# A change to a kernel

A Trainium2 kernel in Tile. Each change is traced through the code before it is run; then its result is given, and at the end why.

## The inputs

From the reference program:

~~~python
D_MODEL = 1024
BATCH = 1
SEQ = 1024
DEPTH = 1
N_MEM = 256
SB_HEADS = 8
SB_HEAD_DIM = 64
SB_WIDTH = SB_HEADS * SB_HEAD_DIM
ML_HEADS = 4
ML_HEAD_DIM = 128
ML_WIDTH = ML_HEADS * ML_HEAD_DIM
ML_CONV = 4
ML_CHUNK = 128
XA_HEADS = 4
XA_HEAD_DIM = 128
XA_WIDTH = XA_HEADS * XA_HEAD_DIM
N_BRANCH = 3
D_FF = 2816
FF_CONV = 3
Q_BLOCK = 128
EPS = 1e-6
IN_SIZES = (SB_WIDTH, SB_WIDTH, SB_WIDTH, ML_WIDTH, ML_WIDTH, ML_WIDTH, ML_WIDTH,
            ML_HEADS, ML_HEADS, XA_WIDTH, N_BRANCH * D_MODEL)
IN_TOTAL = sum(IN_SIZES)
kernel_name = 'stickbreak_mlstm_memxattn_convffn_hybrid'
_drawn_inputs = setup_inputs
def setup_inputs(seed: int = 0) -> dict:
    key = jax.random.key(seed)
    ks = jax.random.split(key, 24)
    def nrm(k, shape, scale):
        return jax.random.normal(k, shape, jnp.float32) * scale
    def gain(k, shape):
        return 1.0 + 0.02 * jax.random.normal(k, shape, jnp.float32)
    return {
        'x': nrm(ks[0], (BATCH, SEQ, D_MODEL), 1.0),
        'mem': nrm(ks[1], (BATCH, N_MEM, D_MODEL), 1.0),
        'g_mix': gain(ks[2], (DEPTH, D_MODEL)),
        'w_in': nrm(ks[3], (DEPTH, D_MODEL, IN_TOTAL), D_MODEL ** -0.5),
        'ml_conv_w': nrm(ks[4], (DEPTH, ML_CONV, 2 * ML_WIDTH), ML_CONV ** -0.5),
        'ml_conv_b': nrm(ks[5], (DEPTH, 2 * ML_WIDTH), 0.01),
        'ml_b_i': nrm(ks[6], (DEPTH, ML_HEADS), 0.1),
        'ml_b_f': jnp.linspace(3.0, 6.0, ML_HEADS, dtype=jnp.float32)[None, :] + nrm(ks[7], (DEPTH, ML_HEADS), 0.1),
        'ml_g_out': gain(ks[8], (DEPTH, ML_HEADS, ML_HEAD_DIM)),
        'g_mem': gain(ks[9], (DEPTH, D_MODEL)),
        'w_mem_kv': nrm(ks[10], (DEPTH, D_MODEL, 2 * XA_WIDTH), D_MODEL ** -0.5),
        'xa_g_q': gain(ks[11], (DEPTH, XA_HEAD_DIM)),
        'xa_g_k': gain(ks[12], (DEPTH, XA_HEAD_DIM)),
        'w_sb_out': nrm(ks[13], (DEPTH, SB_WIDTH, D_MODEL), SB_WIDTH ** -0.5),
        'w_ml_out': nrm(ks[14], (DEPTH, ML_WIDTH, D_MODEL), ML_WIDTH ** -0.5),
        'w_xa_out': nrm(ks[15], (DEPTH, XA_WIDTH, D_MODEL), XA_WIDTH ** -0.5),
        'w_o': nrm(ks[16], (DEPTH, D_MODEL, D_MODEL), D_MODEL ** -0.5),
        'g_ffn': gain(ks[17], (DEPTH, D_MODEL)),
        'w_up': nrm(ks[18], (DEPTH, D_MODEL, 2 * D_FF), D_MODEL ** -0.5),
        'ff_conv_w': nrm(ks[19], (DEPTH, FF_CONV, 2 * D_FF), FF_CONV ** -0.5),
        'ff_conv_b': nrm(ks[20], (DEPTH, 2 * D_FF), 0.01),
        'w_down': nrm(ks[21], (DEPTH, D_FF, D_MODEL), D_FF ** -0.5),
    }
def setup_inputs(seed=0):
    import zlib
    import numpy as np
    out = dict(_drawn_inputs(seed))
    spreads = {}
    factors = {'g_mix': 4.01,
     'ml_conv_b': 64.0,
     'ml_b_i': 200.0,
     'ml_g_out': 96.2,
     'g_mem': 8.0,
     'xa_g_q': 8.0,
     'xa_g_k': 8.0,
     'g_ffn': 13.711,
     'ff_conv_b': 27.327}
    for name, (base, spread) in spreads.items():
        noise = np.random.default_rng([zlib.crc32(name.encode()), seed]).standard_normal(out[name].shape)
        drawn = base * np.exp(spread * noise) if base else spread * noise
        out[name] = __import__('jax').numpy.asarray(drawn.astype(out[name].dtype))
    for name, factor in factors.items():
        out[name] = (out[name] * factor).astype(out[name].dtype)
    return out
~~~

## The kernel

This version passes the check below. Parts that the changes do not touch are left out, as marked.

~~~python
import itertools
import math
from contextlib import ExitStack
import concourse.bass as bass
import concourse.tile as tile
from concourse import mybir
from concourse.masks import make_identity
from concourse._compat import with_exitstack
F32 = mybir.dt.float32
F32R = mybir.dt.float32r
AF = mybir.ActivationFunctionType
ALU = mybir.AluOpType
AX = mybir.AxisListType
PSUM = bass.MemoryType.PSUM
DRAM = bass.MemoryType.DRAM
P = 128
D = 1024
S = 1024
HALF = 512
KT = D // P
NMEM = 256
SBH, SBD = 8, 64
MLH, MLD = 4, 128
XAH, XAD = 4, 128
DFF = 2816
NF = DFF // P
NCH = S // P
EPS = 1e-6
NEG = -1.0
C_GMIX, C_GMEM, C_GFFN, C_CW, C_CB, C_GOUT, C_GQ, C_GK, C_FW, C_FB, C_BI, C_BF, C_END = (
    0, 8, 16, 24, 56, 64, 68, 69, 70, 202, 246, 247, 248)
T_SBQ, T_SBK, T_MLQ, T_MLK, T_MLO, T_XAQ, T_GATE = 0, 4, 8, 12, 16, 20, 24
@with_exitstack
def tile_hybrid_layer(ctx: ExitStack, tc: tile.TileContext, xT, memT, vecs, w_t, w_n, w_kv, w_if,
                      w_br, w_o, w_up, w_dn, outT):
    nc = tc.nc
    const = ctx.enter_context(tc.tile_pool(name="const", bufs=1))
    sb = ctx.enter_context(tc.tile_pool(name="sb", bufs=1))
    mx = ExitStack()
    mlp = mx.enter_context(tc.tile_pool(name="mlp", bufs=1))
    ps = ctx.enter_context(tc.tile_pool(name="ps", bufs=2, space=PSUM))
    px1 = ExitStack()
    psx = [px1.enter_context(tc.tile_pool(name="psx1", bufs=1, space=PSUM))]
    dr = ctx.enter_context(tc.tile_pool(name="dr", bufs=1, space=DRAM))
    uid = [0]
    def nm(s):
        uid[0] += 1
        return f"{s}_{uid[0]}"
    BUFS = {"h": 16, "pg": 16, "U": 5, "y": 2, "sx": 1, "raw": 2, "whi": 2, "wlo": 2, "hf": 4, "me": 2,
            "mw": 4, "sm": 22, "px": 2}
    late = [None]
    def T(shape, tag, dt=F32, bufs=None):
        pool = {"mw": mlp, "mst": mlp, "px": late[0], "sx": late[0]}.get(tag, sb)
        return pool.tile(shape, dt, tag=tag, name=nm(tag), bufs=bufs or BUFS[tag])
    def page(tag="pg", dt=F32):
        return T([P, S], tag, dt)
    def half(dt=F32):
        return T([P, HALF], "hf", dt)
    def wide():
        return T([P, S], "U")
    def two(tag):
        return psx[0].tile([P, 2, HALF], F32, tag=tag, name=nm("ps_" + tag), bufs=1)
    spare = {}
    def small(n, p=P):
        return T([p, n], "sm")
    def bank(tag):
        if tag in ("pj", "pv"):
            return ps.tile([P, HALF], F32, tag=tag, name=nm("ps_" + tag), bufs=2)
        if px1 is not None:
            if not spare.get(tag):
                t = two(tag)
                spare[tag] = [t[:, 1], t[:, 0]]
            return spare[tag].pop()
        return psx[0].tile([P, HALF], F32, tag=tag, name=nm("ps_" + tag), bufs=2)
    def dtile(shape, name):
        return dr.tile(shape, F32, tag=name, name=name)
    def hs(h):
        return slice(h * HALF, (h + 1) * HALF)
    def ts(t):
        return slice(t * P, (t + 1) * P)
    raw_id = T([P, P], "hf")
    make_identity(nc, raw_id)
    ident_r = const.tile([P, P], F32R, tag="ident", name="ident")
    nc.vector.tensor_copy(ident_r, raw_id)
    ident = ident_r.bitcast(F32)
    ones = const.tile([P, P], F32, tag="ones", name="ones")
    nc.vector.memset(ones, 1.0)
    ones_r = const.tile([P, 2], F32R, tag="ones_r", name="ones_r")
    nc.vector.tensor_copy(ones_r, ones[:, :2])
    nhalf = const.tile([P, 8], F32, tag="nhalf", name="nhalf")
    nc.vector.memset(nhalf, -0.5)
    vec = const.tile([P, C_END], F32, tag="vec", name="vec")
    def col(i, n=1):
        return vec[:, i:i + n]
    SOON = 40
    def split(src, hi, lo, eng=None):
        nc.scalar.activation(hi, src, AF.Copy)
        (eng or nc.vector).tensor_sub(lo, src, hi.bitcast(F32))
    def wsplit(src, tag=None, eng=None, raw=None):
        if raw is None:
            raw = T([P, S], "raw")
            nc.sync.dma_start(raw, src)
        hi = T([P, S], tag or "whi", F32R)
        lo = T([P, S], tag or "wlo", F32R)
        split(raw, hi, lo, eng)
        return hi, lo
    def mm3(out, lh, ll, rh, rl, start, stop, more=False):
        nc.tensor.matmul(out, lh, rh, start=start, stop=False, skip_group_check=more)
        nc.tensor.matmul(out, lh, rl, start=False, stop=False, skip_group_check=more)
        nc.tensor.matmul(out, ll, rh, start=False, stop=stop, skip_group_check=more)
    def rstd_cols(ps_cols, n, width):
        c = small(8)[:, :n]
        nc.vector.tensor_scalar(c, ps_cols, 1.0 / width, EPS, op0=ALU.mult, op1=ALU.add)
        r = small(8)[:, :n]
        nc.gpsimd.tensor_tensor(r, c, nhalf[:, :n], op=ALU.pow)
        return r
    def rstd(acc, n):
        nt = n // P
        pc = bank("tr")
        for t in range(nt):
            nc.tensor.matmul(pc[:, t:t + 1], acc[:, ts(t)], ones[:, :1], start=True, stop=True)
        return rstd_cols(pc[:, :nt], nt, D)
    def rstd_rows(acc, n):
        return spread(rstd(acc, n), n // P)
    def spread(r, nt):
        n = nt * P
        dg = half()
        for t in range(nt):
            nc.vector.tensor_scalar(dg[:, ts(t)], ident, r[:, t:t + 1], None, op0=ALU.mult)
        pb = bank("tr")
        nc.tensor.matmul(pb[:, :n], ones, dg[:, :n], start=True, stop=True)
        return pb[:, :n]
# ... lines 133 to 137 left out
    def mem_load(j):
        t = T([P, S], "y")
        mraw.append(t)
        nc.sync.dma_start(t.rearrange("p (k m) -> p k m", k=4), memT[4 * j:4 * j + 4].rearrange("k p m -> p k m"))
        for i in range(4):
            c = slice(i * NMEM, (i + 1) * NMEM)
            nc.scalar.activation(mg[j][:, c], t[:, c], AF.Copy, scale=col(C_GMEM + 4 * j + i))
    mtags = itertools.cycle(("raw", "whi", "wlo"))
    def mem_w(which, b):
        t = T([P, S], next(mtags))
        nc.sync.dma_start(t, w_kv[which, b])
        return t
    gqk = const.tile([P, 1], F32, tag="gqk", name="gqk")
    nc.vector.tensor_mul(gqk, col(C_GQ), col(C_GK))
    xkv_d = dtile([XAH, P, 2, NMEM], "xkv_d")
    def mem_stats():
        for t in mraw:
            nc.scalar.activation(t, t, AF.Square)
        a = mraw[0]
        nc.vector.tensor_add(a, a, mraw[1])
        for n in (512, 256):
            nc.vector.tensor_add(a[:, :n], a[:, :n], a[:, n:2 * n])
        pc = bank("tr")
        for t in range(2):
            nc.tensor.matmul(pc[:, t:t + 1], a[:, ts(t)], ones[:, :1], start=True, stop=True)
        return rstd_cols(pc[:, :2], 2, D)
    def mem_mm(pm, w, b):
        for m in range(2):
            for kk in range(2):
                k = 2 * b + kk
                c = slice((k % 4) * NMEM + m * P, (k % 4) * NMEM + (m + 1) * P)
                nc.tensor.matmul(pm[m], mg[k // 4][:, c], w[:, hs(kk)], start=(k == 0), stop=(k == KT - 1))
# ... lines 170 to 183 left out
    def mem_keys_out(kns):
        for m, kn in enumerate(kns):
            pt = bank("tr")
            for h in range(XAH):
                nc.tensor.transpose(pt[:, ts(h)], kn[:, ts(h)], ident)
            kt = half()
            nc.vector.tensor_scalar(kt, pt, gqk, None, op0=ALU.mult)
            nc.sync.dma_start(xkv_d[:, :, 0, ts(m)].rearrange("h p m -> p h m"), kt.rearrange("p (h m) -> p h m", h=XAH))
    def mem_values(pm, rm):
        for m in range(2):
            v = half()
            nc.scalar.activation(v, pm[m], AF.Copy, scale=rm[:, m:m + 1])
            nc.sync.dma_start(xkv_d[:, :, 1, ts(m)].rearrange("h p v -> p h v"), v.rearrange("p (h v) -> p h v", h=XAH))
# ... lines 197 to 199 left out
    def x_page(h, i):
        t = page()
        nc.sync.dma_start(t.rearrange("p (k r) -> p k r", k=2),
                          xT[2 * i:2 * i + 2, :, hs(h)].rearrange("k p r -> p k r"))
        return t
    def x_stats(xp):
        acc = []
        for i in range(4):
            sq = wide()
            nc.scalar.activation(sq, xp[i], AF.Square)
            acc.append(sq)
            if i:
                nc.vector.tensor_add(acc[0], acc[0], sq)
        a = acc[0][:, hs(0)]
        nc.vector.tensor_add(a, a, acc[0][:, hs(1)])
        return a
    def x_norm(h, xp, rows):
        for j in range(4):
            t = wide()
            for k in (2 * j, 2 * j + 1):
                u = t[:, hs(k % 2)]
                nc.vector.scalar_tensor_tensor(u, xp[j][:, hs(k % 2)], col(C_GMIX + k), rows, op0=ALU.mult, op1=ALU.mult)
                split(u, hh[k][:, hs(h)], hl[k][:, hs(h)])
            nc.sync.dma_start(hn_d[h, j], t)
# ... lines 224 to 238 left out
        src = wraw[:, :, 4 * g:4 * g + 4]
# ... lines 240 to 252 left out
    for b in range(1, 4):
        mem_mm(pv, wv[b], b)
    def proj(src, rh, rl, consume, halves=(1, 0), tag="pj"):
        wh, wl = wsplit(src)
        for h in halves:
            p = bank(tag() if callable(tag) else tag)
            for k in range(KT):
                mm3(p, wh[:, ts(k)], wl[:, ts(k)], rh[k][:, hs(h)], rl[k][:, hs(h)], k == 0, k == KT - 1)
            consume(h, p)
    def proj_in(i, consume):
        proj(w_t[i], hh, hl, consume)
    def proj_chunks(src, consume, halves=(1, 0)):
        with tc.high_priority(offset=SOON):
            wh, wl = wsplit(src)
        for h in halves:
            p = bank("pj")
            for k in range(KT):
                mm3(p, wh[:, ts(k)], wl[:, ts(k)], hh[k][:, hs(h)], hl[k][:, hs(h)], k == 0, k == KT - 1)
                if k in (1, 3, 5):
                    yield
            consume(h, p)
            yield
    def nat_chunks(which, consume, order=range(NCH - 1, -1, -1), ws=(), pauses=(3,)):
        with tc.high_priority(offset=SOON):
            ws = list(ws) + [wsplit(w_n[which, b], None if b < 2 or ws else "pg") for b in range(len(ws), 4)]
        for t in order:
            p = bank("pj")
            for k in range(KT):
                wh, wl = ws[k // 2]
                mm3(p, hh[k][:, ts(t)], hl[k][:, ts(t)], wh[:, hs(k % 2)], wl[:, hs(k % 2)],
                    k == 0, k == KT - 1)
                if k in pauses:
                    yield
            consume(t, p)
            yield
    def sb_qk(p):
        qs = [page(dt=F32R) for _ in range(2)]
        ks = [page(dt=F32R) for _ in range(2)]
        kz = [page(dt=F32R) for _ in range(2)]
        A, B = slice(0, 64), slice(64, 128)
        nc.gpsimd.memset(kz[0][B].bitcast(F32), 0.0)
        nc.gpsimd.memset(kz[1][A].bitcast(F32), 0.0)
        def eq(h, b):
            c = hs(h)
            nc.scalar.activation(qs[0][A, c], b[A], AF.Copy)
            nc.scalar.activation(qs[1][B, c], b[B], AF.Copy)
            nc.vector.tensor_sub(qs[0][B, c], b[A], qs[0][A, c].bitcast(F32))
            nc.vector.tensor_sub(qs[1][A, c], b[B], qs[1][B, c].bitcast(F32))
        def ek(h, b):
            c = hs(h)
            nc.scalar.activation(ks[0][A, c], b[A], AF.Copy)
            nc.scalar.activation(ks[1][B, c], b[B], AF.Copy)
            nc.scalar.activation(ks[0][B, c], b[A], AF.Copy)
            nc.scalar.activation(ks[1][A, c], b[B], AF.Copy)
            nc.vector.tensor_sub(kz[0][A, c], b[A], ks[0][A, c].bitcast(F32))
            nc.vector.tensor_sub(kz[1][B, c], b[B], ks[1][B, c].bitcast(F32))
        return (qs, ks, kz), lambda *a: itertools.chain(proj_chunks(w_t[T_SBQ + p], eq, *a),
                                                        proj_chunks(w_t[T_SBK + p], ek, *a))
    y_d = [dtile([4, P, S], f"y{b}_d") for b in range(3)]
    def store_y(b, j, h, src_ps):
        t = T([P, HALF], "me")
        nc.scalar.activation(t, src_ps, AF.Copy)
        nc.sync.dma_start(y_d[b][j, :, hs(h)], t)
    PIECES = [(rb, o) for rb in range(NCH - 1, -1, -1) for o in range(0, NCH - rb, 4)]
    carry = [None]
    acc_pv = [None]
    def sb_weights(p, st, rb, o):
# ... lines 320 to 323 left out
        for a in range(2):
            nc.tensor.matmul(z[:, a, :w], qs[a][:, ts(rb)], ks[a][:, c], start=True, stop=False)
            nc.tensor.matmul(z[:, a, :w], qs[a][:, ts(rb)], kz[a][:, c], start=False, stop=True)
        f, g = T([P, 2, HALF + 1], "U"), T([P, 2, HALF], "U")
        nc.scalar.activation(f[:, :, 1:w + 1], z[:, :, :w], AF.Sigmoid, scale=-0.125)
        nc.scalar.activation(g[:, :, :w], z[:, :, :w], AF.Sigmoid, scale=0.125)
        if o == 0:
            nc.gpsimd.memset(f[:, :, 0:1], 1.0)
            for t, fill in ((f[:, :, 1:P + 1], 1.0), (g[:, :, :P], 0.0)):
                nc.gpsimd.affine_select(out=t, in_=t, pattern=[[0, 2], [1, P]], compare_op=ALU.is_gt, fill=fill,
                                        base=0, channel_multiplier=-1)
        else:
            nc.vector.tensor_copy(f[:, :, 0:1], carry[0])
        for a in range(2):
            nc.vector.tensor_tensor_scan(f[:, a, 1:w + 1], f[:, a, 1:w + 1], f[:, a, 1:w + 1],
                                         1.0 if o == 0 else f[:, a, 0:1], op0=ALU.mult, op1=ALU.bypass)
        nc.vector.tensor_mul(g[:, :, :w], g[:, :, :w], f[:, :, 0:w])
        carry[0] = f[:, :, w:w + 1]
        return g
    def sb_turn(rb, o, g):
        m = min(4, NCH - rb - o)
        w = m * P
        pt = two("tr")
        for a in range(2):
            for j in range(m):
                nc.tensor.transpose(pt[:, a, ts(j)], g[:, a, ts(j)], ident)
        wt = T([P, 2, HALF], "y")
        nc.scalar.activation(wt[:, :, :w], pt[:, :, :w], AF.Copy)
        return wt
    def sb_apply(p, rb, o, wt):
        nb = NCH - rb
        m = min(4, nb - o)
        if rb % 4 == 3 and o == 0:
            acc_pv[0] = bank("pv")
        pv = acc_pv[0]
        for j in range(m):
            s = rb + o + j
            for a in range(2):
                nc.tensor.matmul(
                    pv[64 * a:64 * a + 64, ts(rb % 4)],
                    sbv[s // 2][:, s % 2, (2 * p + a) * 64:(2 * p + a + 1) * 64],
                    wt[:, a, ts(j)], start=(o + j == 0), stop=(o + j == nb - 1))
        if rb % 4 == 0 and o + 4 >= nb:
            store_y(0, p, rb // 4, pv)
    if_d = dtile([2, MLH, S], "if_d")
    def gates_if():
        for h in (1, 0):
            p = bank("pj")
            for k in range(KT):
                nc.tensor.matmul(p[:100], wif[:, k, :100], hh[k][:, hs(h)], start=(k == 0), stop=False)
                nc.tensor.matmul(p[:100], wif[:, k, :100], hl[k][:, hs(h)], start=False, stop=(k == KT - 1))
            for g in range(2):
                a, b = half(), half()
                nc.scalar.activation(a[:MLH], p[64 + 32 * g:68 + 32 * g], AF.Copy)
                nc.vector.scalar_tensor_tensor(b[:MLH], p[32 * g:32 * g + 4], vec[:MLH, C_BI + g:C_BI + g + 1],
                                               a[:MLH], op0=ALU.add, op1=ALU.add)
                nc.sync.dma_start(if_d[g, :, hs(h)], b[:MLH])
            yield
    st, chunks = sb_qk(0)
    early = []
    for b in range(2):
        raw = T([P, S], "y")
        nc.sync.dma_start(raw, w_n[0, b])
        early.append(wsplit(None, "pg", raw=raw))
    xp[0] = [x_page(0, i) for i in range(4)]
    for _ in chunks((1,)):
        pass
    sbv = {}
    def ev_sbv(t, p):
        if t % 2:
            sbv[t // 2] = T([P, 2, HALF], "pg")
        nc.scalar.activation(sbv[t // 2][:, t % 2, :], p, AF.Copy)
    gif = gates_if()
    next(gif)
    vals = nat_chunks(0, ev_sbv, ws=early)
    for _ in range(2):
        next(vals)
    a = x_stats(xp[0])
    for _ in range(1):
        next(vals)
    r = rstd(a, HALF)
    for _ in range(2):
        next(vals)
    x_norm(0, xp[0], spread(r, 4))
    for _ in range(3):
        next(vals)
    kn = mem_keys(pk, rm)
    mem_values(pv, rm)
    for _ in range(4):
        next(vals)
    mem_keys_out(kn)
    for _ in vals:
        pass
    for _ in itertools.chain(gif, chunks((0,))):
        pass
    R = NCH * MLH
    def suffix(cur, op, ring):
        s = 1
        while s < P:
            nxt = next(ring)
            nc.vector.tensor_tensor(nxt[:, :P - s], cur[:, :P - s], cur[:, s:], op=op)
            nc.vector.tensor_copy(nxt[:, P - s:], cur[:, P - s:])
            cur = nxt
            s *= 2
        return cur
    me_d = dtile([2, R, P], "me_d")
    cols = const.tile([P, 3, R], F32, tag="cols", name="cols")
    def gate_rows():
        boxes = [T([P, MLH, P], "mw") for _ in range(2)]
        gi, gf, e, u, lu, bcur, r6, r7 = (boxes[i // 4][:R, i % 4] for i in range(8))
        for g, t in ((0, gi), (1, gf)):
            nc.sync.dma_start(t, if_d[g].rearrange("h (c t) -> c h t", t=P))
        nc.scalar.activation(e, gf, AF.Abs)
        nc.scalar.activation(e, e, AF.Exp, scale=-1.0)
        nc.vector.tensor_scalar(u, e, 1.0, None, op0=ALU.add)
        nc.scalar.activation(lu, u, AF.Ln)
        nc.vector.scalar_tensor_tensor(e, u, 1.0, e, op0=ALU.subtract, op1=ALU.subtract)
        nc.vector.reciprocal(u, u)
        nc.vector.tensor_mul(e, e, u)
        nc.vector.tensor_sub(lu, lu, e)
        nc.vector.scalar_tensor_tensor(bcur, gf, 0.0, lu, op0=ALU.min, op1=ALU.subtract)
        bcum = suffix(bcur, ALU.add, itertools.cycle((r6, r7)))
        ga = gi
        nc.vector.tensor_sub(ga, gi, bcum)
        amax = suffix(ga, ALU.max, itertools.cycle((e, u)))
        bl_d = dtile([2, R], "bl_d")
        nc.sync.dma_start(bl_d[0].rearrange("(r o) -> r o", o=1), bcum[:, 0:1])
        nc.sync.dma_start(bl_d[1].rearrange("(r o) -> r o", o=1), amax[:, 0:1])
        yield
        last = wide()[:MLH, :16]
        for g in range(2):
            nc.sync.dma_start(last[:, 8 * g:8 * g + 8].rearrange("h (c o) -> h c o", o=1),
                              bl_d[g].rearrange("(c h o) -> h c o", h=MLH, o=1))
        mp = small(8, MLH)
        nc.gpsimd.memset(mp, 0.0)
        for c in range(NCH - 1, 0, -1):
            nc.gpsimd.tensor_scalar(mp[:, c - 1:c], mp[:, c:c + 1], last[:, 8 + c:9 + c], last[:, c:c + 1],
                                    op0=ALU.max, op1=ALU.add)
        mp_d = dtile([NCH, MLH], "mp_d")
        nc.sync.dma_start(mp_d.rearrange("c (h o) -> h c o", o=1), mp.rearrange("h (c o) -> h c o", o=1))
        yield
        mprev = small(1, R)
        nc.sync.dma_start(mprev, mp_d.rearrange("c (h o) -> (c h) o", o=1))
        gm, ge, gw, gfl = gf, lu, bcur, u
        nc.gpsimd.tensor_scalar(gm, amax, mprev, -1.0, op0=ALU.max, op1=ALU.mult)
        nc.scalar.activation(ge, gm, AF.Exp, bias=mprev)
        nc.scalar.activation(gw, ga, AF.Exp, bias=gm[:, 0:1])
        nc.gpsimd.tensor_sub(gfl, gm, bcum)
        nc.scalar.activation(gfl, gfl, AF.Exp)
        nc.sync.dma_start(me_d[0], gm)
        nc.sync.dma_start(me_d[1], ge)
        yield
        pt = bank("tr")
        for i, t in enumerate((ga, gw, gfl)):
            nc.tensor.transpose(pt[:, i * R:(i + 1) * R], t, ident[:R, :R])
        nc.scalar.activation(cols.rearrange("p a r -> p (a r)"), pt[:, :3 * R], AF.Copy)
        yield
    rows_step = gate_rows()
    v_d = dtile([NCH, P, HALF], "v_d")
    def ev_v(t, p):
        v = half()
        nc.scalar.activation(v, p, AF.Copy)
        nc.sync.dma_start(v_d[t], v)
    weights, turned = [], []
    def turn_next():
        p, rb, o, g = weights.pop(0)
        turned.append((p, rb, o, sb_turn(rb, o, g)))
    def apply_two():
        for _ in range(2):
            sb_apply(*turned.pop(0))
    for p in range(4):
        now = st
        if p < 3:
            st, chunks = sb_qk(p + 1)
            chunks = chunks()
        else:
            chunks = nat_chunks(1, ev_v, [0, 1, 2, 3, 7, 6, 5, 4], pauses=(1, 3, 5))
        for n, (rb, o) in enumerate(PIECES):
            g = sb_weights(p, now, rb, o)
            if len(turned) == 2:
                apply_two()
            if len(weights) == 2:
                turn_next()
            weights.append((p, rb, o, g))
            for _ in range(1 if n % 2 == 0 or n in (1, 3) else 2):
                next(chunks, None)
            if (p, n) == (0, 2):
                next(rows_step)
        if p < 3:
            for _ in chunks:
                pass
    apply_two()
    turn_next()
    next(chunks)
    next(chunks)
    turn_next()
    next(chunks)
    next(chunks)
    apply_two()
    spare.clear()
    px1.close()
    px1 = None
    psx[0] = ctx.enter_context(tc.tile_pool(name="psx2", bufs=2, space=PSUM))
    gate_d = dtile([3 * KT, P, S], "gate_d")
    def gate_out(i, h, src, dst):
        nc.scalar.activation(dst, src, AF.Tanh, scale=0.5)
        nc.sync.dma_start(gate_d[i, :, hs(h)], dst)
    cyc = [0, 0, 0, 0]
    LONG, SHORT = ["pj", "tr"], ["pv", "z"]
    RAWS = [itertools.chain(("raw", "raw", "pg"), itertools.repeat("raw")), itertools.repeat("pg")]
    def turn(i, tags):
        cyc[i] += 1
        return tags[cyc[i] % len(tags)]
    def pair(tag):
        t = T([P, 2, HALF], tag, F32R)
        return t[:, 0], t[:, 1]
    def quarter(tag):
        return [pair(tag) for _ in range(4)]
    def qring(src, soon=SOON):
        t = pair(turn(0, ("whi", "wlo")))
        with tc.high_priority(offset=soon):
            split(src, *t)
        return t
    def prod(p, a, b, start=True):
        for k in range(4):
            mm3(p, a[0][:, ts(k)], a[1][:, ts(k)], *b[k], start and k == 0, k == 3, not start)
    def halves(src, tag):
        if tag == "me":
            t = [T([P, HALF], tag) for _ in range(2)]
            for i in range(2):
                nc.sync.dma_start(t[i], src[:, hs(i)])
            return t
        r = T([P, S], tag)
        nc.sync.dma_start(r, src)
        return r[:, hs(0)], r[:, hs(1)]
    def sums(eng, w, s1, s2):
        a1, b1, a2, b2 = w
        eng.tensor_add(s1, a2, b2)
        eng.tensor_sub(a2, a1, a2)
        eng.tensor_sub(s2, s1, a1)
    def seven(w1, w2, x, done, eng=None, ready=None):
        eng = eng or nc.vector
        w, s1, s2 = ready or ((*halves(w1, next(RAWS[0])), *halves(w2, next(RAWS[1]))), None, None)
        a1, b1, a2, b2 = w
        L, p2 = bank(turn(2, LONG)), bank(turn(3, SHORT))
        prod(L, qring(a1), x["au"])
        c1 = wide()
        up, lo = c1[:, hs(1)], c1[:, hs(0)]
        nc.scalar.activation(up, L, AF.Copy)
        prod(p2, qring(b1), x["bu"])
        nc.vector.tensor_add(up, up, p2)
        if not ready:
            s1, s2 = half(), a1
            sums(eng, w, s1, s2)
        yield
        prod(L, qring(s2), x["t2"], False)
        c2 = wide()
        nc.scalar.activation(c2[:, hs(1)], L, AF.Copy)
        R = bank(turn(3, SHORT))
        prod(R, qring(a2), x["t3"])
        yield
        prod(L, qring(s1), x["t1"], False)
        nc.scalar.activation(c2[:, hs(0)], L, AF.Copy)
        nc.vector.tensor_add(c2[:, hs(0)], c2[:, hs(0)], R)
        eng.tensor_sub(b1, b1, s2)
        yield
        prod(L, qring(b1), x["bl"], False)
        nc.scalar.activation(lo, L, AF.Copy)
        done(0, c1)
        prod(R, qring(b2), x["t4"], False)
        nc.vector.tensor_add(c2[:, hs(1)], c2[:, hs(1)], R)
        done(1, c2)
        yield
    def middle(u):
        next(u)
        next(u)
    def staged(units, ahead=1):
        units = list(units)
        live = [u for u in units[:ahead]]
        for u in live:
            next(u)
            yield
        for u in units[:ahead]:
            middle(u)
            yield
        todo = units[ahead:]
        for i, u in enumerate(units):
            new = todo.pop(0) if todo and i >= ahead - 1 else None
            if new:
                next(new)
                yield
            next(u)
            yield
            if new:
                middle(new)
                yield
    def halves_of(k0, h):
        return [(hh[k][:, hs(h)], hl[k][:, hs(h)]) for k in range(k0, k0 + 4)]
    def doubles(*tags):
        d = [[T([P, S], tag, F32R) for _ in range(2)] for tag in (tags[0], tags[-1])]
        return d, [(d[k // 2][0][:, hs(k % 2)], d[k // 2][1][:, hs(k % 2)]) for k in range(4)]
    gx = {"au": halves_of(0, 1), "bu": halves_of(4, 1), "bl": halves_of(4, 0), "t3": halves_of(0, 0)}
    gd = {}
    for n in ("t2", "t1", "t4"):
        gd[n], gx[n] = doubles("pg")
    def gx_part(j):
        au, al, bl, bu = wide(), wide(), wide(), wide()
        for t, h, i in ((au, 1, j), (al, 0, j), (bl, 0, 2 + j), (bu, 1, 2 + j)):
            nc.sync.dma_start(t, hn_d[h, i])
        nc.vector.tensor_sub(al, al, au)
        nc.vector.tensor_sub(bl, bl, al)
        split(bl, *gd["t2"][j])
        nc.vector.tensor_sub(au, bl, au)
        for i in range(2):
            split(au[:, hs(i)], *gx["t3"][2 * j + i])
        split(al, *gd["t1"][j])
        nc.vector.tensor_sub(bu, bu, bl)
        split(bu, *gd["t4"][j])
    def gate_unit(i):
        def done(j, c):
            nc.scalar.activation(c, c, AF.Tanh, scale=0.5)
            nc.sync.dma_start(gate_d[i + j], c)
        return seven(w_t[T_GATE + i], w_t[T_GATE + i + 1], gx, done)
    xq_d = dtile([XAH, P, S], "xq_d")
    ss_d = dtile([XAH, S], "ss_d")
    def xa_q(h0):
        def done(g, c):
            nc.sync.dma_start(xq_d[h0 + g], c)
            sq = T([P, S], "y")
            nc.scalar.activation(sq, c, AF.Square)
            pc = bank("tr")
            for h in (1, 0):
                nc.tensor.matmul(pc[64 * h:64 * h + 1], ones[:, :1], sq[:, hs(h)], start=True, stop=True)
            for h in (1, 0):
                nc.scalar.activation(sq[:1, hs(h)], pc[64 * h:64 * h + 1], AF.Copy)
            nc.sync.dma_start(ss_d[h0 + g:h0 + g + 1], sq[:1])
        return seven(w_t[T_XAQ + h0], w_t[T_XAQ + h0 + 1], gx, done)
    KAP = (0.5, 0.5 / math.sqrt(MLD))
    cw = const.tile([P, 44], F32, tag="cw", name="cw")
# ... lines 663 to 667 left out
    def conv(u, taps, bias, out):
        nc.scalar.activation(out, u, AF.Identity, bias=bias, scale=taps[0])
        for s in range(1, len(taps)):
            nc.vector.scalar_tensor_tensor(out[:, :S - s], u[:, s:], taps[s], out[:, :S - s],
                                           op0=ALU.mult, op1=ALU.add)
    qk_d = dtile([2 * MLH, P, S], "qk_d")
    o_d = dtile([MLH, P, S], "o_d")
    def ml_qk(i):
        def done(g, c):
            j = 4 * g + i
            y = T([P, S], "y")
            conv(c, [cw[:, 4 * j + 3 - s:4 * j + 4 - s] for s in range(4)], cw[:, 32 + j:33 + j], y)
            nc.scalar.activation(c, y, AF.Tanh, scale=0.5 / KAP[g])
            nc.vector.scalar_tensor_tensor(y, c, 1.0, y, op0=ALU.add, op1=ALU.mult)
            nc.sync.dma_start(qk_d[j], y)
        return seven(w_t[T_MLQ + i], w_t[T_MLK + i], gx, done)
    def ml_o(j):
        def done(g, c):
            nc.scalar.activation(c, c, AF.Tanh, scale=0.5)
            nc.vector.tensor_scalar(c, c, 1.0, cw[:, 40 + j + g:41 + j + g], op0=ALU.add, op1=ALU.mult)
            nc.sync.dma_start(o_d[j + g], c)
        return seven(w_t[T_MLO + j], w_t[T_MLO + j + 1], gx, done)
    def ml_load(c):
        qk = T([P, 2, MLH, P], "y")
        for i in range(2):
            nc.sync.dma_start(qk[:, i], qk_d[4 * i:4 * i + 4, :, ts(c)].rearrange("h p t -> p h t"))
        rows = []
        for i in range(2):
            rows.append(T([P, MLH, P], "me"))
            nc.sync.dma_start(rows[i].rearrange("p h t -> p (h t)"),
                              me_d[i, 4 * c:4 * c + 4].rearrange("h t -> (h t)").partition_broadcast(P))
        return qk[:, 0], qk[:, 1], *rows
    def ml_chunk(c, loaded, state, vx, hm, kw):
        q, k, mm, ee = loaded
        heads = range(MLH)
        r0 = 4 * c
        def spread_cols(x):
            return x.unsqueeze(2).to_broadcast([P, MLH, P])
        nc.gpsimd.affine_select(out=mm, in_=mm, pattern=[[0, MLH], [-1, P]], compare_op=ALU.is_ge,
                                fill=-1e30, base=0, channel_multiplier=1)
        for g in range(2):
# ... lines 709 to 713 left out
        dec = small(MLH)
        nc.gpsimd.tensor_copy(dec, ee[:, :, 0])
        nc.vector.tensor_mul(qt, q, ee)
        pz = bank("z").rearrange("p (h t) -> p h t", h=MLH)
# ... lines 718 to 726 left out
        rd = small(MLH)
        first = state[0] is None
        for g in range(2):
            pn = bank("tr")[:, :258].rearrange("p (h v) -> p h v", h=2)
            for i in range(2):
                h = 2 * g + i
                if not first:
                    nc.tensor.matmul(pn[:, i], qt[:, h], state[g][:, i], start=True, stop=False)
                nc.tensor.matmul(pn[:, i], dt_[:, h], vx[g][:, i], start=first, stop=True)
# ... lines 736 to 763 left out
        py = bank("tr").rearrange("p (h t) -> p h t", h=MLH)
# ... lines 765 to 771 left out
    def go(n):
        for _ in range(n):
            next(dense, None)
    for j in range(2):
        gx_part(j)
        for _ in range(6):
# ... lines 778 to 787 left out
    kept = page().rearrange("p (n h t) -> p n h t", n=2, h=MLH)
    vx = [T([P, 2, 129], "hf") for _ in range(2)]
    for t in vx:
        nc.gpsimd.memset(t[:, :, 128:129], 1.0)
    old = None
    loaded = ml_load(NCH - 1)
    for c in range(NCH - 1, -1, -1):
        new = ml_chunk(c, loaded, state, vx, kept[:, 0], kept[:, 1])
        next(new)
        if old:
# ... lines 798 to 808 left out
    def xa_attn(h):
# ... lines 810 to 814 left out
        kvh, kvl = (T([P, 2, NMEM], "mw", F32R) for _ in range(2))
        split(kv, kvh, kvl)
        qw = T([P, S], "y")
        nc.sync.dma_start(qw, xq_d[h])
        for hf in (1, 0):
            qp = page(dt=F32R)
            qh, ql = qp[:, hs(0)], qp[:, hs(1)]
            split(qw[:, hs(hf)], qh, ql)
            pw = wide()
            prs = [pw[:, hs(i)] for i in range(2)]
            for t2 in range(2):
                z = bank("z")
                t0 = 4 * hf + 2 * t2
                for i in range(2):
                    mm3(z[:, i * NMEM:(i + 1) * NMEM], qh[:, ts(2 * t2 + i)], ql[:, ts(2 * t2 + i)],
                        kvh[:, 0], kvl[:, 0], True, True)
                mx, sm = small(2), small(2)
                nc.vector.reduce_max(mx, z.rearrange("p (t m) -> p t m", t=2), axis=AX.X)
                nc.vector.scalar_tensor_tensor(mx, mx, -1.0, rs[:, t0:t0 + 2], op0=ALU.mult, op1=ALU.mult)
                pr = prs[t2]
                for i in range(2):
                    c = slice(i * NMEM, (i + 1) * NMEM)
# ... lines 837 to 844 left out
            for m in range(2):
                pts = bank("tr")
                for t in range(4):
                    nc.tensor.transpose(pts[:, ts(t)],
                                        prs[t // 2][:, t % 2 * NMEM + m * P:t % 2 * NMEM + (m + 1) * P], ident)
                pTs.append((half(F32R), T([P, HALF], "mw", F32R)))
                split(pts, *pTs[m])
            pv = bank("z")
            for m in range(2):
# ... lines 854 to 858 left out
        for _ in range(4):
# ... lines 860 to 862 left out
    for _ in dense:
        pass
    mx.close()
    late[0] = ctx.enter_context(tc.tile_pool(name="late", bufs=1))
    merged = [page() for _ in range(KT)]
    def get_gate(i):
        th = wide()
        nc.sync.dma_start(th, gate_d[i])
        return th
    ths = {i: get_gate(i) for i in range(2)}
    ys = None
    for i in range(3 * KT):
        b, n = i // KT, i % KT
        if n == 0:
            ys = [wsplit(y_d[b][j], "h" if b else "pg") for j in range(4)]
        if n % 2 == 0:
            wh, wl = wsplit(w_br[b, n // 2])
        th = ths.pop(i)
        for h in (1, 0):
# ... lines 882 to 886 left out
            if b == 0:
                nc.vector.scalar_tensor_tensor(dst, t, 1.0, p, op0=ALU.add, op1=ALU.mult)
            else:
                nc.vector.scalar_tensor_tensor(t, t, 1.0, p, op0=ALU.add, op1=ALU.mult)
                nc.vector.tensor_add(dst, dst, t)
        if i + 2 < 3 * KT:
# ... lines 893 to 895 left out
    for h in (1, 0):
        for n in range(KT):
            split(merged[n][:, hs(h)], m_hi[n][:, hs(h)], m_lo[n][:, hs(h)])
    x1_d = dtile([KT, P, S], "x1_d")
    full = [page() for _ in range(4)]
    def h2_upper(rows, x1s, k):
        t = full[k // 2][:, hs(k % 2)]
        nc.vector.scalar_tensor_tensor(t, x1s[k], col(C_GFFN + k), rows, op0=ALU.mult, op1=ALU.mult)
        split(t, *(bau, bbu)[k // 4][k % 4])
    bau, bbu = quarter("pg"), quarter("h")
    diff = [page("h") for _ in range(2)]
    early = None
    for h in (1, 0):
        x1s = []
        acc = half()
        x1p = [wide() if h else T([P, S], ("y", "px")[i // 2]) for i in range(4)]
        def ev(d):
            def f(h, p):
                xr = half()
                nc.sync.dma_start(xr, xT[d, :, hs(h)])
                x1 = x1p[d // 2][:, hs(d % 2)]
                nc.vector.scalar_tensor_tensor(x1, p, 0.5, xr, op0=ALU.mult, op1=ALU.add)
                nc.sync.dma_start(x1_d[d, :, hs(h)], x1)
                x1s.append(x1)
                if d == 0:
                    nc.scalar.activation(acc, x1, AF.Square)
                else:
                    nc.scalar.activation(xr, x1, AF.Square)
                    nc.vector.tensor_add(acc, acc, xr)
                if h == 0 and 0 < d <= 4:
                    nc.scalar.activation(x1s[d - 1], x1s[d - 1], AF.Copy, scale=col(C_GFFN + d - 1))
                if h == 0 and d >= 4:
                    nc.vector.scalar_tensor_tensor(diff[(d - 4) // 2][:, hs(d % 2)], x1, col(C_GFFN + d), x1s[d - 4],
                                                   op0=ALU.mult, op1=ALU.subtract)
            return f
        for d in range(KT):
            if h == 0 and d == 3:
                w = (*halves(w_up[0], "me"), *halves(w_up[NF], "h"))
                early = w, T([P, HALF], "sx"), wide()[:, :HALF]
                sums(nc.gpsimd, *early)
            proj(w_o[d], m_hi, m_lo, ev(d), halves=(h,))
            if h == 0 and d > 0:
                if d == 1:
                    rows = rstd_rows(kept[0], HALF)
                for k in range(KT * (d - 1) // 7, KT * d // 7):
                    h2_upper(rows, kept[1], k)
        kept = (acc, x1s)
    act_d = dtile([NF // 2, 2, P, S], "act_d")
    RAWS[:] = itertools.cycle(("raw", "raw", "px", "px", "me")), itertools.cycle(("h", "pg", "pg", "h"))
    LONG[:], SHORT[:] = ["pj", "tr"], ["pv", "z"]
    def ffn_up(f):
        ys = {}
        def done(g, c):
            i = g * NF + f
            ys[g] = y = T([P, S], "y")
            conv(c, [col(C_FW + 3 * i + 2 - s) for s in range(3)], col(C_FB + i), y)
            if g:
                nc.scalar.activation(y, y, AF.Silu)
                nc.vector.tensor_mul(ys[0], ys[0], y)
                if f // 2 == 5:
                    nc.sync.dma_start(act_d[5, f % 2], ys[0])
                else:
                    nc.sync.dma_start(act_d[f // 2, :, :, hs(f % 2)].rearrange("h p r -> p h r"),
                                      ys[0].rearrange("p (h r) -> p h r", h=2))
        return seven(w_up[f], w_up[NF + f], fx, done, nc.gpsimd if f < 3 else None, early if f == 0 else None)
    fd, fx = {}, {"au": bau, "bu": bbu}
    for n, tags in (("t2", ("h",)), ("t3", ("pg",)), ("t1", ("h",)), ("bl", ("pg",)), ("t4", ("h", "pg"))):
        fd[n], fx[n] = doubles(*tags)
    units = [ffn_up(f) for f in range(NF)]
    rows = rstd_rows(kept[0], HALF)
    first = units[:3]
    for u in first:
        next(u)
    with tc.high_priority(offset=300):
        for j in range(2):
            for i in range(2):
                nc.vector.tensor_mul(diff[j][:, hs(i)], diff[j][:, hs(i)], rows)
            nc.vector.tensor_add(full[j], full[j], diff[j])
            split(full[j], *fd["t2"][j])
        for j in range(2):
            split(diff[j], *fd["t3"][j])
    for u in first[:2]:
        next(u)
    for j in range(2):
        bl = x1p[2 + j]
        for i in range(2):
            nc.vector.scalar_tensor_tensor(bl[:, hs(i)], bl[:, hs(i)], col(C_GFFN + 4 + 2 * j + i), rows,
                                           op0=ALU.mult, op1=ALU.mult)
        nc.vector.tensor_sub(x1p[j], bl, full[j])
        split(x1p[j], *fd["t1"][j])
    for u in first[:2]:
        next(u)
    for j in range(2):
        split(x1p[2 + j], *fd["bl"][j])
        nc.gpsimd.tensor_sub(full[2 + j], full[2 + j], full[j])
        split(full[2 + j], *fd["t4"][j])
    next(first[0])
    middle(first[2])
    next(first[1])
    last = first[2]
    for u in units[3:]:
        next(u)
        next(last)
        middle(u)
        last = u
    next(last)
    NJ, AHEAD = 6, 60
    odd = {}
    def act_load(q, h, j, tag):
        if j < 5:
            t = page(tag)
            nc.sync.dma_start(t, act_d[6 * (1 - q) + j, h])
            return t
        if q not in odd:
            odd[q] = page("pg")
            nc.sync.dma_start(odd[q], act_d[5, 1 - q])
        return odd[q][:, hs(h)]
    wcount = itertools.count()
    def w_load(q, i, j, tag=None):
        tag = tag or ("raw", "px" if len(wc) == 0 else "y")[next(wcount) % 2]
        t = page() if tag == "pg" else T([P, S], tag)
        if j == 5:
            nc.sync.dma_start(t[:, :HALF], w_dn[i, 5][:, hs(1 - q)])
            return t[:, :HALF]
        nc.sync.dma_start(t, w_dn[i, 6 * (1 - q) + j])
        return t
    def splits(src, tags):
        t = [half(F32R) if src.shape[1] == HALF else T([P, S], tag, F32R) for tag in tags]
        split(src, *t)
        return t
    def product(banks, weight, act, start, beside=None, ring=("pg", "h")):
        for j in range(NJ):
            with tc.high_priority(offset=AHEAD):
                wt = splits(weight(j), ("whi", "wlo"))
                ac = splits(act(j), ring)
            if beside:
                beside(j)
            for kk in range(2 if j < 5 else 1):
                for d in range(4):
                    c = slice(kk * HALF + d * P, kk * HALF + (d + 1) * P)
                    mm3(banks[d], wt[0][:, c], wt[1][:, c], ac[0][:, hs(kk)], ac[1][:, hs(kk)],
                        start and j == 0 and kk == 0, j == 5, not start)
    def x1_load(i, h):
        out = []
        for j in range(2):
            t = wide()
            d = 4 * i + 2 * j
            nc.sync.dma_start(t.rearrange("p (k r) -> p k r", k=2), x1_d[d:d + 2, :, hs(h)].rearrange("k p r -> p k r"))
            out += [t[:, hs(0)], t[:, hs(1)]]
        return out
    def grow(o, banks):
        with tc.high_priority(offset=SOON):
            for d in range(4):
                nc.vector.tensor_add(o[d], o[d], banks[d])
    def store(o, i, h):
        for d in range(4):
            nc.sync.dma_start(outT[4 * i + d, :, hs(h)], o[d])
    R = [bank(turn(2, LONG)) for _ in range(4)]
    L = [bank(turn(3, SHORT)) for _ in range(4)]
    au, al, bu, bl, wc = [], [], [], [], []
    def kept_as(lst, t):
        lst.append(t)
        return t
    def lower(j):
        al.append(act_load(0, 0, j, "h"))
        bl.append(act_load(1, 0, j, "h"))
    def beside2(j):
        if j % 2:
            lower(j // 2)
            if j > 1:
                t3(j // 2 - 1)
    def beside1(j):
        if j % 2 == 0:
            lower(3 + j // 2)
            t3(2 + j // 2)
        else:
            t2(j // 2)
        if j == 5:
            t3(5)
    def beside7(j):
        if j % 2 == 0:
            t2(3 + j // 2)
    def t3(j):
        nc.vector.tensor_sub(al[j], bl[j], al[j])
    def t2(j):
        nc.vector.tensor_add(au[j], au[j], al[j])
    def t1(j):
        nc.vector.tensor_sub(al[j], bl[j], au[j])
    def t4(j):
        nc.vector.tensor_sub(bu[j], bu[j], au[j])
        return bu[j]
    def s3(j):
        nc.vector.tensor_sub(wc[j], wc[j], w_load(0, 1, j))
        return wc[j]
    def s2(j):
        nc.vector.tensor_sub(wc[j], w_load(1, 1, j), wc[j])
        return wc[j]
    def s1(j):
        t = w_load(0, 0, j)
        nc.vector.tensor_add(t, t, wc[j])
        return t
    def s4(j):
        t = w_load(1, 0, j)
        nc.vector.tensor_sub(t, t, wc[j])
        return t
    product(R, lambda j: w_load(1, 0, j), lambda j: kept_as(bu, act_load(1, 1, j, "h" if j < 4 else "pg")), True, beside2)
    o1u = x1_load(0, 1)
    grow(o1u, R)
    product(L, lambda j: kept_as(wc, w_load(0, 0, j, "pg")), lambda j: kept_as(au, act_load(0, 1, j, "pg")), True, beside1, ("raw", "y"))
    grow(o1u, L)
    store(o1u, 0, 1)
    product(R, s3, lambda j: al[j], True, beside7)
    o2l = x1_load(1, 0)
    grow(o2l, R)
    product(L, s2, lambda j: au[j], False)
    o2u = x1_load(1, 1)
    grow(o2u, L)
    product(R, lambda j: w_load(1, 1, j), t4, False, t1)
    grow(o2u, R)
    store(o2u, 1, 1)
    product(L, s1, lambda j: al[j], False)
    grow(o2l, L)
    store(o2l, 1, 0)
# ... lines 1119 to 1123 left out
def _lay_out(inp):
    import numpy as np
    f = {k: np.asarray(v) for k, v in inp.items()}
    def tiles(w):
        n = w.shape[1] // P
        return w.reshape(KT, P, n, P).transpose(2, 1, 0, 3).reshape(n, P, KT * P)
    def wide(w):
        return w.reshape(4, 2, P, HALF).transpose(0, 2, 1, 3).reshape(4, P, 2 * HALF)
    def cols(v):
        return v.reshape(-1, P).T
# ... lines 1134 to 1150 left out
    a["w_up"] = tiles(f["w_up"][0])
# ... lines 1152 to 1167 left out
_ARGS = ("xT", "memT", "vecs", "w_t", "w_n", "w_kv", "w_if", "w_br", "w_o", "w_up", "w_dn")
def kernel(**inputs):
# ... lines 1170 to 1175 left out
    for name in _ARGS:
        v = laid[name]
        arrays[f"in_{name}_dram"] = v
        args.append(nc.dram_tensor(f"in_{name}_dram", v.shape, mybir.dt.from_np(v.dtype), kind="ExternalInput").ap())
    args.append(nc.dram_tensor("out_0_dram", (KT, P, S), F32, kind="ExternalOutput").ap())
# ... lines 1181 to 1186 left out
~~~

## The check

Each version is built for the chip and then run in the instruction-level simulator with its race detector on. The run must end, and the outputs must be finite and agree with the reference within bounds. A version can fail by a data race, a semaphore race, a deadlock, NaN or inf, wrong values, a read of memory that it has not written, or a refusal by the build. The simulator fills memory that was never written with NaN and refuses most reads of bytes that still belong to an earlier tile. Tile gives a tile its slot at its first write; tiles of one tag take their slots in the order in which the code first writes them, while other ready work may be reordered; a deadlock over slots is found when the kernel is built.

## Change 1, to the kernel above

~~~diff
--- before.py
+++ after.py
@@ -576,11 +576,11 @@
             s1, s2 = half(), a1
             sums(eng, w, s1, s2)
         yield
-        prod(L, qring(s2), x["t2"], False)
+        prod(L, qring(s2, 1000 if ready else SOON), x["t2"], False)
         c2 = wide()
         nc.scalar.activation(c2[:, hs(1)], L, AF.Copy)
         R = bank(turn(3, SHORT))
-        prod(R, qring(a2), x["t3"])
+        prod(R, qring(a2, 1000 if ready else SOON), x["t3"])
         yield
         prod(L, qring(s1), x["t1"], False)
         nc.scalar.activation(c2[:, hs(0)], L, AF.Copy)
@@ -962,10 +962,12 @@
     for n, tags in (("t2", ("h",)), ("t3", ("pg",)), ("t1", ("h",)), ("bl", ("pg",)), ("t4", ("h", "pg"))):
         fd[n], fx[n] = doubles(*tags)
     units = [ffn_up(f) for f in range(NF)]
-    rows = rstd_rows(kept[0], HALF)
     first = units[:3]
-    for u in first:
-        next(u)
+    next(first[0])
+    next(first[1])
+    r = rstd(kept[0], HALF)
+    next(first[2])
+    rows = spread(r, 4)
     with tc.high_priority(offset=300):
         for j in range(2):
             for i in range(2):
~~~

### Trace

1. Hunk 1, in `seven`: the splits of `s2` and `a2` run at offset 1000 when `ready` is set, else at `SOON` = 40. It touches tags `whi`/`wlo` and no shape. Hunk 2: `rows = rstd_rows(kept[0], HALF)`, formerly ahead of three `next(u)`, becomes unit 0, unit 1, `r = rstd(...)`, unit 2, `rows = spread(r, 4)`. It touches PSUM tag `tr`, the unit banks, and tags `hf` and `sm`.

2. Hunk 1: can the raised priority put `s2` into a slot ahead of earlier tiles? Only unit 0 has `ready` (`early if f == 0`). `qring` alternates `whi` and `wlo`, two slots each. In code order units 0, 1 and 2 write `a1`, `b1` first, and tiles of one tag are first written in code order, so the offset cannot pass them. The data is unit 0's `early`: `sums(nc.gpsimd, *early)` wrote `s1`, `a2` and `s2` during the `w_o` loop, before these reads. Closed.

3. Operands of hunk 2: `rstd` returns `small(8)[:, :4]` for n = 512, and `spread(r, 4)` gives n = 512, the same calls that `rstd_rows` makes. `rows` is assigned before its first use in the `high_priority(offset=300)` block. The shadowed name `r` has no later reader in the printed part that follows. Closed.

4. Tag `hf` has four slots. Live ones here: `kept[0]` (acc), `s1` of unit 1, `s1` of unit 2, and `dg`. That is four; unit 0 takes no `half()` because `ready` is set. After `rstd`, acc is free as well. Room remains.

5. PSUM `tr`: after `px1 = None`, `bank("tr")` is a tile in pool `psx2` with `bufs=2`. Which tag does each unit's `L` take? `L = bank(turn(2, LONG))`, and `turn` increments before indexing `["pj", "tr"]`, so an odd count gives `tr`. Units built earlier cover two weight tiles each: `xa_q` 4 tiles, `ml_qk` 8, `ml_o` 4, `gate_unit` 24. Forty tiles make 20 units, all drained by `for _ in dense`. The list that builds `dense` is left out, but the printed users of counter 2 before the FFN are these units. Count 21 gives unit 0 `tr`, 22 gives unit 1 `pj`, 23 gives unit 2 `tr`.

6. Old order of first writes on `tr`: `pc`, `pb` (rows), unit 0 `L`, unit 2 `L`. `pc` frees after `rstd_cols`, unit 0 takes its slot, and unit 2 waits for `rows`. The readers of `rows` are multiplies on `diff` and on `x1p[2 + j]`, which wait for no unit's result, so that wait ends. The count agrees with a passing kernel.

7. New order on `tr`: unit 0 `L` in slot 0, `pc` in slot 1, unit 2 `L`, then `pb`. `pc` is read by the `tensor_scalar` in `rstd_cols` and frees. Unit 2's `prod(L, qring(a1), x["au"])` takes slot 1. `pb`'s matmul in `spread` then needs unit 0's `L` or unit 2's `L` to be released.

8. When is unit 0's `L` released? Its last reader is `nc.scalar.activation(lo, L, AF.Copy)` in the last stage, behind `prod(L, qring(s2), x["t2"], False)`. `x["t2"]` is filled by `split(full[j], *fd["t2"][j])`, after `tensor_add(full[j], full[j], diff[j])`, after `diff[j] * rows`. `rows` is `pb`. Thus `pb` waits for unit 0's `L`, which waits for `t2`, which waits for `pb`. Unit 2's `L` has the same need for `t2`.

9. Can reordering break the cycle? Priority moves ready work, but unit 2's `L` is first written before `pb` in the code, so it keeps the slot order within `tr`. Raising the split to 1000 only fills `whi`/`wlo` sooner; the matmul still needs `t2`. Nothing else frees a `tr` slot, and every product of this accumulation goes to the same `L`.

10. Would the other parity close it? With unit 0 on `pj`, `tr` would hold unit 1 `L`, then `pc`, then `pb` in `pc`'s slot, and no cycle would arise. The verdict therefore rests on the even count of 20. `LONG[:]` is set again before the FFN, which changes tags but not `cyc`; a left-out use of counter 2 could shift the parity.

11. Forecast: hunk 1 is harmless. Hunk 2 puts the row-scale bank behind two long-lived `tr` accumulators that need its contents. On the printed count this is a slot cycle on every schedule, expected to be found when the kernel is built.

Verdict before the run: it deadlocks (chance of passing: 17 in 100).

### Result

The version deadlocked.

~~~text
DeadlockException: Deadlock detected!
Tile raw_1523_9505 (needed by I-9506, InstDMACopy from kernel.py::557) is waiting for a slot of tag 'raw' of pool 'sb' (bufs=2); all of that tag's slots are held by raw_1427_8717, raw_1438_8769.
Tile px_1471_9092 (needed by I-9093, InstDMACopy from kernel.py::557) is waiting for a slot of tag 'px' of pool 'late' (bufs=2); all of that tag's slots are held by px_1350_8305, px_1351_8306.
Tile me_1506_9367 (needed by I-9369, InstDMACopy from kernel.py::554) is waiting for a slot of tag 'me' of pool 'sb' (bufs=2); all of that tag's slots are held by me_1373_8442, me_1505_9366.
Tile wlo_1456_8909 (needed by I-8910, InstActivation from kernel.py::97) is waiting for a slot of tag 'wlo' of pool 'sb' (bufs=2); all of that tag's slots are held by wlo_1448_8833, wlo_1452_8866.
Tile ps_tr_1447_8817 (needed by I-8818, InstMatmult from kernel.py::131) is waiting for a slot of tag 'tr' of pool 'psx2' (bufs=2); all of that tag's slots are held by ps_tr_1422_8682, ps_tr_1440_8773.
Tile whi_1457_8927 (needed by I-8928, InstActivation from kernel.py::97) is waiting for a slot of tag 'whi' of pool 'sb' (bufs=2); all of that tag's slots are held by whi_1451_8851, whi_1455_8884.
If the tiles on a line above must be live at the same time, raise bufs= for their tag or give some of them another tag.
  line 1183, in kernel: with tile.TileContext(nc) as tc:
~~~

## Trying a fix

Steps 7 and 8 found this fault: `ps_tr_1447`, the `pb` of `spread`, waits for both `tr` slots, held by `ps_tr_1422` (unit 0's `L`) and `ps_tr_1440` (unit 2's). A repair must write `pb` before unit 2's `L`, keeping a unit between statistic and spread.

~~~diff
--- before.py
+++ after.py
@@ -965,8 +965,8 @@
     first = units[:3]
     next(first[0])
+    r = rstd(kept[0], HALF)
     next(first[1])
-    r = rstd(kept[0], HALF)
+    rows = spread(r, 4)
     next(first[2])
-    rows = spread(r, 4)
     with tc.high_priority(offset=300):
         for j in range(2):
~~~

On `tr` the order becomes unit 0's `L`, `pc`, `pb`, unit 2's `L`. `pb` takes the slot of `pc`, which needs only `rstd_cols`; unit 1's `L` is on `pj`. Unit 2 then waits for the readers of `rows`, which need no unit's result, as in the passing kernel. `hf` still holds at most four tiles: acc, `dg` and two `s1`. The remaining risk is a second fault from the raised splits, judged small because their slot order is unchanged. Chance of passing: 90 in 100.

The patched version passed the check.

The run confirms that the row bank's new place ends the deadlock; the patched version was not run on a chip. The patch cures the fault. It gives up unit 1 ahead of `rstd` and unit 2 between `rstd` and `spread`; unit 1 now stands between them. "A repair must write `pb` before unit 2's `L`" is too strong: by the argument of step 10 the other parity would also avoid this cycle, though it was not run. The raised splits were not tested alone.

## Why change 1 failed

The rule comes from the code: `bank("tr")` has two slots in `psx2`, and a slot is free only after its tile's last reader, so a bank whose contents two accumulators need cannot queue behind both. Before the change, `rows = rstd_rows(kept[0], HALF)` stood ahead of the units, so the row bank had its slot first. Unit 0's `L` waited for the release of `pc`, and unit 2's `L` for the readers of `rows`, which need no unit's result.

On a chip. The build stops while the instructions are being ordered, so no program exists and nothing reaches a chip.

The trace in hindsight. The outcome was reached by the right cause; steps 7 and 8 decided it. The recount in step 5 holds: 4 + 8 + 4 + 24 = 40 tiles, 20 units, so count 21 gives `tr`, 22 `pj`, 23 `tr`. Steps 5 and 10 rested on the left-out lines that build `dense`; the message settles that doubt, because units 0 and 2 hold the tag and unit 1's bank is not among the holders. Step 10's other parity was not run: the patched version keeps the parity and changes only the order. The trace named no second fault, and none showed.

To carry over. When a change moves the first write of a tile behind longer-lived tiles of the same tag, work out which tiles take that tag, round-robin counter included, and whether enough of them can be released without the moved tile's result to leave it a slot.
